# A change to a kernel

A Trainium2 kernel in raw Bass. Each change is traced through the code before it is run; then its result is given, and at the end why.

## The inputs

From the reference program:

~~~python
D_MODEL = 1024
BATCH = 1
SEQ = 512
DEPTH = 2
CHUNK = 64
N_MEM = 256
N_MIXERS = 4
EPS = 1e-6
ROPE_THETA = 10000.0
A_EXPAND = 128
A_HEADS = D_MODEL // A_EXPAND
A_KDIM = A_EXPAND
A_VDIM = D_MODEL // A_HEADS
A_WIDTH = A_HEADS * A_KDIM
B_KERNEL = 31
B_WIDTH = D_MODEL
C_HEAD_DIM = 64
C_Q_HEADS = D_MODEL // C_HEAD_DIM
C_GROUP = 8
C_KV_HEADS = C_Q_HEADS // C_GROUP
C_WINDOW = 128
C_WINDOW_CHUNKS = C_WINDOW // CHUNK
C_Q_WIDTH = C_Q_HEADS * C_HEAD_DIM
C_KV_WIDTH = C_KV_HEADS * C_HEAD_DIM
D_HEAD_DIM = 64
D_HEADS = D_MODEL // D_HEAD_DIM
D_WIDTH = D_HEADS * D_HEAD_DIM
D_QBLOCK = 128
X_HEADS = 4
X_HEAD_DIM = 128
X_WIDTH = X_HEADS * X_HEAD_DIM
MIX_WIDTH = D_MODEL
OUT_IN = MIX_WIDTH + X_WIDTH
A_IN = 4 * A_WIDTH + X_WIDTH
B_IN = 2 * B_WIDTH + X_WIDTH
C_IN = C_Q_WIDTH + 2 * C_KV_WIDTH + X_WIDTH
D_IN = 3 * D_WIDTH + D_HEADS + X_WIDTH
FFN_HIDDEN = -(-8 * D_MODEL // (3 * 256)) * 256
kernel_name = "hybrid_interleaved_streaming_trunk"
~~~

The reference program's inputs, by name, type and shape:

~~~text
x: float32 [1, 512, 1024]
mem: float32 [1, 256, 1024]
positions: int32 [1, 512]
norm_mix_g: float32 [2, 1024]
norm_ffn_g: float32 [2, 1024]
w_out: float32 [2, 1536, 1024]
xattn_w_kv: float32 [2, 1024, 1024]
ffn_w_gu: float32 [2, 1024, 5632]
ffn_w_down: float32 [2, 2816, 1024]
mem_norm_g: float32 [1024]
final_norm_g: float32 [1024]
a_w_in: float32 [1, 1024, 4608]
a_b_in: float32 [1, 4608]
a_lb_table: float32 [3, 1024]
a_onorm_g: float32 [1, 128]
b_w_in: float32 [1, 1024, 2560]
b_b_in: float32 [1, 2560]
b_dw_w: float32 [1, 31, 1024]
b_dw_b: float32 [1, 1024]
b_ln_g: float32 [1, 1024]
b_ln_b: float32 [1, 1024]
c_w_in: float32 [0, 1024, 1792]
c_b_in: float32 [0, 1792]
c_sinks: float32 [0, 16]
d_w_in: float32 [0, 1024, 3600]
d_b_in: float32 [0, 3600]
~~~

## The kernel

This version passes the check below. Parts that the changes do not touch are left out, as marked.

~~~python
from contextlib import ExitStack
import concourse.bass as bass
from concourse import mybir
F32 = mybir.dt.float32
F32R = mybir.dt.float32r
U32 = mybir.dt.uint32
ALU = mybir.AluOpType
ACT = mybir.ActivationFunctionType
AX_X = mybir.AxisListType.X
P = 128
EPS = 1e-6
CHUNK = 1024
def trunk(nc, x, mem, g_mix, g_ffn, w_out, w_kv, w_gu, w_down, g_mem, g_fin,
          a_w, a_b, a_lb, a_on, b_w, b_b, b_dw, b_dwb, b_lng, b_lnb, out):
    S, D = x.shape[1], x.shape[2]
# ... lines 16 to 21 left out
    NH = D // P
    FH = w_down.shape[1]
    FT = FH // P
    MIXT = KT + XH
# ... lines 26 to 42 left out
    sizes = [("kv0", 2 * XH), ("xq0", XH), ("val", 2 * GT), ("head", 3 * NH),
# ... lines 44 to 50 left out
    for name, n in (("kv0", XH), ("xq0", XH), ("head", 3 * NH), ("gu0", 2 * FT),
# ... lines 52 to 58 left out
    vec_rows, col, at = [], {}, 0
    for name, ap in (("mix0", g_mix[0]), ("mix1", g_mix[1]), ("ffn0", g_ffn[0]), ("ffn1", g_ffn[1]),
                     ("mem", g_mem), ("fin", g_fin), ("a_b", a_b[0]), ("lb0", a_lb[0]), ("lb1", a_lb[1]),
                     ("lb2", a_lb[2]), ("a_on", a_on[0])):
        n = ap.shape[0] // P
        vec_rows.append((0, at, ap.rearrange("(r c) -> r c", c=P), n))
        col[name] = at
# ... lines 66 to 69 left out
    for name, ap in (("b_b", b_b[0]), ("dwb", b_dwb[0]), ("lng", b_lng[0]), ("lnb", b_lnb[0])):
        n = ap.shape[0] // P
        vec_rows.append((1, at, ap.rearrange("(r c) -> r c", c=P), n))
        col[name] = base + at
# ... lines 74 to 81 left out
    col["dw"] = base
    NCOL = base + 2 * half
    with ExitStack() as ctx:
        where = [nc.sbuf_base + (-nc.sbuf_base) % 64]
        def place(name, shape, dt=F32, at=None):
# ... lines 87 to 94 left out
        def sem(name):
            return ctx.enter_context(nc.semaphore(name))
# ... lines 97 to 100 left out
        cst = place("cst", [P, NCOL])
        headc = place("headc", [P, 6, NH])
# ... lines 103 to 126 left out
        mixH = place("mixH", [P, MIXT, S], F32R)
        mixL = place("mixL", [P, MIXT, S], F32R)
# ... lines 129 to 134 left out
        gb = place("gb", [P, 2, S])
# ... lines 136 to 139 left out
        oinv = place("oinv", [P, S])
        mixt = place("mixt", [P, S])
# ... lines 142 to 176 left out
        ps = ctx.enter_context(nc.psum_tensor("ps", [P, 8, 512], F32))
# ... lines 178 to 185 left out
        m_ss, m_ms, m_inv, m_row = sem("m_ss"), sem("m_ms"), sem("m_inv"), sem("m_row")
        m_tr, m_g, m_hi, m_lo = sem("m_tr"), sem("m_g"), sem("m_hi"), sem("m_lo")
        lbc = sem("lbc")
        lbe = sem("lbe")
        x_tr = sem("x_tr")
        kv_done = sem("kv_done")
        x_upd = sem("x_upd")
        xg_ready, xg_hi, xg_lo = sem("xg_ready"), sem("xg_hi"), sem("xg_lo")
        sq_ready, sq_sum = sem("sq_ready"), sem("sq_sum")
        stat_done = sem("stat_done")
        ms_ready = sem("ms_ready")
        r_ready = sem("r_ready")
        xq_ready = sem("xq_ready")
        sc_done, mx_ready, p_exp, p_norm = sem("sc_done"), sem("mx_ready"), sem("p_exp"), sem("p_norm")
        p_inv = sem("p_inv")
        pt_done, pt_ready, xo_done, xo_hi, xo_lo = (sem("pt_done"), sem("pt_ready"), sem("xo_done"),
                                                    sem("xo_hi"), sem("xo_lo"))
        v_done = sem("v_done")
        hc_ready = sem("hc_ready")
        h_act = sem("h_act")
        k_ready = sem("k_ready")
# ... lines 207 to 213 stand in the diff
        act_step, act_lo = sem("act_step"), sem("act_lo")
        c_sig, c_u, c_uhi, c_ulo, c_tap, c_y = (sem("c_sig"), sem("c_u"), sem("c_uhi"), sem("c_ulo"), sem("c_tap"),
                                                sem("c_y"))
        c_dw, c_diag, c_pe = sem("c_dw"), sem("c_diag"), sem("c_pe")
        k_free, q_free = sem("k_free"), sem("q_free")
        c_sum = sem("c_sum")
        c_mid_pe, c_mid = sem("c_mid_pe"), sem("c_mid")
        c_cent, c_sq, c_sqs = sem("c_cent"), sem("c_sq"), sem("c_sqs")
        c_mu, c_var, c_less = sem("c_mu"), sem("c_var"), sem("c_less")
# ... lines 223 to 229 stand in the diff
            return 5 if r == KT - 1 else 2 + r % 2
        def turn_bank(layer, h):
            return 6 if layer and h == XH - 1 else 4
        def at_chunk(base, i=0, k=0):
            return base + i * k, base // 2 + i * (k // 2), base % 2
        @block.sync
        def _(sp):
            def fetch(n, source, shape):
                num, par = n
                if not isinstance(source.offset, int):
                    sp.lower_val(source.offset * 4)
                if not (isinstance(num, int) and num < 2):
                    sp.wait_ge(lo_ready, num - 1)
                sp.dma_start(raw[:, par, :].rearrange("p (k c) -> p k c", c=shape), source).then_inc(landed[par], 16)
            def columns(w, c0):
                return w.rearrange("(k p) c -> p k c", p=P)[:, :, bass.ds(c0, P)]
            def rows(w, k0, c0):
                return w.rearrange("(k p) c -> p k c", p=P)[:, bass.ds(k0, 2), c0:c0 + 512]
            sp.dma_start(mrow[:, :, :], mem[0].rearrange("(t p) d -> p t d", p=P)).then_inc(s_mem, 16)
            for c in range(2 * XH):
# ... lines 250 to 258 left out
            for layer in range(2):
                if layer == 0:
# ... lines 261 to 266 left out
                    n = first["head"]
                    with sp.Fori(0, NH // 2) as i:
# ... lines 269 to 305 left out
        def _(pool):
            step = [0]
            def link(ins):
                step[0] += 1
                ins.then_inc(s_pool, 1)
                pool.wait_ge(s_pool, step[0])
# ... lines 312 to 317 left out
            for lv in range(1, MASKED):
                L = 1 << (lv - 1)
                nb = P // (2 * L)
                odd = mask[:, lv, :].rearrange("p (n two l) -> p n two l", two=2, l=L)[:, :, 1, :]
# ... lines 322 to 327 left out
            def sum_squares(norm, k0, k1):
                for k in range(max(k0, 1), k1):
# ... lines 330 to 332 left out
                    nc.gpsimd.tensor_tensor(sqsum[:, :], sqsum[:, :], sq[:, k % 2, :], ALU.add).then_inc(sq_sum, 1)
            def lo(base, i=0, k=0):
                num, half, par = at_chunk(base, i, k)
                pool.wait_ge(hi_ready, num + 1)
                nc.gpsimd.tensor_tensor(wL[:, par, :], raw[:, par, :], wH[:, par, :].bitcast(F32),
                                        ALU.subtract).then_inc(lo_ready, 1)
# ... lines 339 to 342 left out
            n = first["head"]
            pool.wait_ge(lo_ready, n + 2)
            with pool.Fori(0, 3 * NH // 2) as i:
# ... lines 346 to 349 left out
            for m in range(0, KT, KT // 2):
                pool.wait_ge(m_hi, KT + m + KT // 2)
                nc.gpsimd.tensor_tensor(memL[:, m:m + KT // 2, :], memN[:, m:m + KT // 2, :],
                                        memH[:, m:m + KT // 2, :].bitcast(F32), ALU.subtract).then_inc(m_lo, KT // 2)
# ... lines 354 to 357 left out
            def sum_tile(k):
# ... lines 359 to 361 left out
                nc.gpsimd.tensor_tensor(ysum[:, :], (y[:, 0, :] if k == 1 else ysum[:, :]), y[:, k, :],
                                        ALU.add).then_inc(c_sum, 1)
            def centre_tile(k):
                pool.wait_ge(c_mid, 1)
                pool.wait_ge(c_sum, k)
                nc.gpsimd.tensor_tensor(y[:, k, :], y[:, k, :], mid[:, :], ALU.subtract).then_inc(c_cent, 1)
            def square_sum(k):
# ... lines 369 to 371 left out
                nc.gpsimd.tensor_tensor(sqsum[:, :], (square_slot(0) if k == 1 else sqsum[:, :]), square_slot(k),
                                        ALU.add).then_inc(c_sqs, 1)
            def diagonals(r):
# ... lines 375 to 378 left out
                for dg, weights, at in ((dH, cst, col["dw"]), (dL, dwl, 0)):
                    w = weights[:, at:at + TAPS * KT].rearrange("p (t k) -> p t k", k=KT)[:, TAPS - n:, r:r + 1]
                    ins = nc.gpsimd.tensor_tensor(dg[:, 0:n, :], ident[:, :].unsqueeze(1).broadcast_to([P, n, P]),
                                                  w.broadcast_to([P, n, P]), ALU.mult)
                ins.then_inc(c_diag, 1)
            diagonals(0)
            for r in range(KT):
# ... lines 386 to 399 left out
                nc.gpsimd.tensor_tensor(upL[:, :], upad[:, :], upH[:, :].bitcast(F32), ALU.subtract).then_inc(c_ulo, 1)
# ... lines 401 to 409 left out
        def _(act):
            def hi(base, i=0, k=0):
                num, half, par = at_chunk(base, i, k)
                if isinstance(num, int) and num >= NCH:
                    return
                act.wait_ge(landed[par], half * 16 + 16)
                if not isinstance(num, int) or num >= 2:
# ... lines 417 to 461 left out
            def attn_out(layer, h):
                a = XH * layer + h
                act.wait_ge(xo_done, a + 1)
                nc.scalar.activation(mixH[:, KT + h, :], ps[:, turn_bank(layer, h), :], ACT.Copy).then_inc(xo_hi, 1)
# ... lines 466 to 477 left out
                nc.scalar.activation(memH[:, k, :], memN[:, k, :], ACT.Copy).then_inc(m_hi, 1)
            act.wait_ge(lbc, 3 + NLB)
            nc.scalar.activation(small[:, 16:16 + NLB * NH], small[:, 16:16 + NLB * NH], ACT.Exp).then_inc(lbe, 1)
            for c in range(2 * XH):
                hi(first["kv0"] + c + 2)
                prep(0, c)
            for layer in range(2):
                if layer == 0:
                    n = first["xq0"]
                    for c in range(XH):
                        hi(n + c + 2)
                        if c == 0:
                            root(0)
                        act.wait_ge(tile_free, tile0["xq0"] + c + 1)
                        b = col["a_b"] + 4 * KT + c
                        nc.scalar.activation(xq[:, c, :], evt[:, c % 2, :], ACT.Identity, bias=cst[:, b:b + 1]).then_inc(xq_ready, 1)
                    n = first["val"]
                    for h in range(XH):
                        attn_exp(0, h)
                        hi(n + 2 * h + 2)
# ... lines 498 to 528 stand in the diff
                        b = col["b_b"] + 2 * KT + c
                        nc.scalar.activation(xq[:, c, :], xgt[:, c % 2, :], ACT.Identity, bias=cst[:, b:b + 1]).then_inc(xq_ready, 1)
                    def square(k):
                        act.wait_ge(c_cent, k + 1)
                        if k >= 4:
                            act.wait_ge(c_sqs, max(k - 4, 1))
                        nc.scalar.activation(square_slot(k), y[:, k, :], ACT.Square).then_inc(c_sq, 1)
                    for r in range(KT):
                        for pos, kind, c in rounds[r]:
                            hi(first["mix1"] + pos + 2)
                            if kind == "gate" and r > XH:
                                attn_pt(1, r - XH - 1)
                            if kind == "K":
                                act.wait_ge(chunk_done, first["mix1"] + pos + 1)
                                nc.scalar.activation(KTs[1][:, c, :], ps[:, 6, 0:M], ACT.Copy).then_inc(k_free, 1)
                            if kind == "V" and c == XH - 1:
                                act.wait_ge(chunk_done, first["mix1"] + pos + 1)
                                nc.scalar.activation(VMs[1][:, :, :], ps[:, 4:4 + MT, :], ACT.Copy).then_inc(kv_done, 1)
                            if kind == "value":
                                if r == 0:
                                    root(2)
# ... lines 550 to 552 left out
                                b = col["b_b"] + KT + r
                                nc.scalar.activation(gate[:, :], evt[:, 0, :], ACT.Sigmoid, bias=cst[:, b:b + 1]).then_inc(c_sig, 1)
# ... lines 555 to 559 left out
                                nc.scalar.activation(upH[:, :], upad[:, :], ACT.Copy).then_inc(c_uhi, 1)
                                if r > XH:
                                    attn_out(1, r - XH - 1)
                                if r >= XH:
                                    attn_exp(1, r - XH)
                                if r == XH:
                                    act.wait_ge(c_mid_pe, 1)
                                    nc.scalar.activation(mid[:, :], ps[:, 5, :], ACT.Copy, scale=1.0 / (MID * P)).then_inc(c_mid, 1)
                                for k in centre[r]:
                                    square(k)
                def swish(k0, k1):
                    for k in range(k0, k1):
                        act.wait_ge(c_norm, k + 2)
                        if k >= 2:
                            act.wait_ge(mix_lo, NH + k - 1)
                        nc.scalar.activation(evt[:, k % 2, :], xgt[:, k % 2, :], ACT.Silu,
                                             scale=cst[:, col["lng"] + k:col["lng"] + k + 1],
                                             bias=cst[:, col["lnb"] + k:col["lnb"] + k + 1]).then_inc(c_act, 1)
                        act.wait_ge(c_act, k + 2)
                        nc.scalar.activation(mixH[:, k, :], evt[:, k % 2, :], ACT.Copy).then_inc(mix_hi, 1)
                n = first[f"out{layer}"]
# ... lines 581 to 589 stand in the diff
                        swish(0, 2)
                    hi(n + c + 2)
                    if layer == 1 and c == 0:
                        attn_pt(1, XH - 1)
                        attn_out(1, XH - 1)
                        act.wait_ge(c_norm, 1)
                        nc.scalar.activation(rsd[:, :], msq[:, :], ACT.Sqrt).then_inc(c_act, 1)
                    if layer == 1 and c == 1:
                        swish(2, 6)
                    if layer == 1 and c == 2:
                        swish(6, KT)
                    for k in {NG - 1: (0, 1), NG: (2, 3), 2 * NG - 1: range(GT, KT)}.get(c, ()):
                        prep(2 * layer + 1, k)
                def ffn(b, i):
                    j = b + i
                    hi(first[f"gu{layer}"] + 2 * b + 2, i, 2)
                    if b == 0:
                        root(2 * layer + 1)
                    act.wait_ge(tile_free, tile0[f"gu{layer}"] + 2 * j + 1)
                    if b or layer:
                        act.wait_ge(act_step, 2 * (FT * layer + j) - 1)
# ... lines 611 to 645 left out
        def _(dve):
# ... lines 647 to 652 left out
            def lo(base, i=0, k=0):
                num, half, par = at_chunk(base, i, k)
                if isinstance(num, int) and num >= NCH:
                    return
                dve.wait_ge(hi_ready, num + 1)
                V.tensor_tensor(wL[:, par, :], raw[:, par, :], wH[:, par, :].bitcast(F32),
                                ALU.subtract).then_inc(lo_ready, 1)
            def gain(norm, k):
                done = KT * norm + k
                if norm == 4:
                    dve.wait_ge(x_upd, done + 1)
                    V.tensor_scalar(yT[:, k, :], xT[:, k, :], cst[:, col["fin"] + k:col["fin"] + k + 1], None,
                                    ALU.mult).then_inc(f_y, 1)
# ... lines 666 to 671 left out
                V.tensor_scalar(xgt[:, k % 2, :], xT[:, k, :], cst[:, col[name] + k:col[name] + k + 1], None,
                                ALU.mult).then_inc(xg_ready, 1)
            def gain_lo(norm, k):
# ... lines 675 to 677 left out
                V.tensor_tensor(xgL[:, k, :], xgt[:, k % 2, :], xgH[:, k, :].bitcast(F32),
                                ALU.subtract).then_inc(xg_lo, 1)
            def renew(norm, ks):
                for k in ks:
                    V.tensor_tensor(xT[:, k, :], ps[:, k, :], xT[:, k, :], ALU.add).then_inc(x_upd, 1)
# ... lines 683 to 686 left out
            def mean_square(norm):
                dve.wait_ge(stat_done, norm + 1)
                if norm in (0, 4):
                    link(V.tensor_scalar(small[:, 64:64 + ST], ps[:, 7 if norm else 3, 0:ST], 1.0 / D, EPS, ALU.mult, ALU.add))
                    ins = V.reciprocal(small[:, 64:64 + ST], small[:, 64:64 + ST])
# ... lines 692 to 694 left out
                link(V.tensor_scalar(msq[:, :], ps[:, 4 if norm == 2 else 2, :], 1.0 / D, EPS, ALU.mult, ALU.add))
                V.reciprocal(msq[:, :], msq[:, :]).then_inc(ms_ready, 1)
            def scaled(par):
                return V.tensor_tensor(evt[:, par, :], ps[:, par, :], rinv[:, :], ALU.mult)
            def attn_max(layer, h):
# ... lines 700 to 702 left out
                V.tensor_scalar(small[:, 80:80 + ST], small[:, 88:88 + ST], -XSCALE, None,
                                ALU.mult).then_inc(mx_ready, 1)
            def attn_norm(layer, h):
                a = XH * layer + h
                dve.wait_ge(p_exp, a + 1)
                if layer:
                    V.reciprocal(small[:, 92:92 + ST], small[:, 84:84 + ST]).then_inc(p_inv, 1)
                    return
                link(V.reciprocal(small[:, 92:92 + ST], small[:, 84:84 + ST]))
                V.tensor_tensor(prob[:, :, :], prob[:, :, :],
                                small[:, 92:92 + ST].unsqueeze(2).broadcast_to([P, ST, M]),
                                ALU.mult).then_inc(p_norm, 1)
            def attn_lo(layer, h):
                a = XH * layer + h
                dve.wait_ge(xo_hi, a + 1)
                V.tensor_tensor(mixL[:, KT + h, :], ps[:, turn_bank(layer, h), :], mixH[:, KT + h, :].bitcast(F32),
                                ALU.subtract).then_inc(xo_lo, 1)
            dve.wait_ge(m_ss, MT)
            link(V.tensor_scalar(small[:, 2:2 + MT], small[:, 0:MT], 1.0 / D, EPS, ALU.mult, ALU.add))
            V.reciprocal(small[:, 2:2 + MT], small[:, 2:2 + MT]).then_inc(m_ms, 1)
            dve.wait_ge(s_tr, 1)
            V.tensor_copy(cst[:, :], ps[:, 3, 0:NCOL]).then_inc(s_cst, 1)
            dve.wait_ge(m_inv, 1)
            for t in range(MT):
                V.tensor_scalar(mrow[:, t, :], mrow[:, t, :], small[:, 4 + t:5 + t], None, ALU.mult).then_inc(m_row, 1)
# ... lines 728 to 730 left out
            for k in range(KT):
                dve.wait_ge(m_tr, k + 1)
                V.tensor_scalar(memN[:, k, :], ps[:, 4 + k % 4, 0:M], cst[:, col["mem"] + k:col["mem"] + k + 1],
                                None, ALU.mult).then_inc(m_g, 1)
                dve.wait_ge(m_hi, k + 1)
                V.tensor_tensor(memL[:, k, :], memN[:, k, :], memH[:, k, :].bitcast(F32),
                                ALU.subtract).then_inc(m_lo, 1)
            table = [cst[:, col[f"lb{r}"]:col[f"lb{r}"] + NH] for r in range(NLB)]
            shifted = small[:, 16:16 + NLB * NH].rearrange("p (r h) -> p r h", h=NH)
            top = small[:, 8:8 + NH]
            link(V.tensor_tensor(top, table[0], table[1], ALU.max))
            link(V.tensor_tensor(top, top, table[2], ALU.max))
            for r in range(NLB):
                link(V.tensor_tensor(shifted[:, r, :], table[r], top, ALU.subtract))
            dve.wait_ge(lbe, 1)
            link(V.tensor_tensor(top, shifted[:, 0, :], shifted[:, 1, :], ALU.add))
            link(V.tensor_tensor(top, top, shifted[:, 2, :], ALU.add))
            link(V.reciprocal(top, top))
            link(V.tensor_tensor(headc[:, 4, :], shifted[:, 0, :], top, ALU.mult))
            link(V.tensor_scalar(headc[:, 5, :], headc[:, 4, :], -1.0, 1.0, ALU.mult, ALU.add))
            link(V.tensor_copy(headc[:, 0:4, :], cst[:, col["a_b"]:col["a_b"] + 4 * NH].rearrange("p (k h) -> p k h", h=NH)))
            link(V.tensor_copy(dwh[:, :], cst[:, col["dw"]:col["dw"] + TAPS * KT]))
            V.tensor_tensor(dwl[:, :], cst[:, col["dw"]:col["dw"] + TAPS * KT], dwh[:, :].bitcast(F32), ALU.subtract).then_inc(c_dw, 1)
# ... lines 754 to 765 left out
            for layer in range(2):
                if layer == 0:
# ... lines 768 to 779 left out
                    for h in range(XH):
# ... lines 781 to 785 left out
                        if c % GT == GT - 1:
                            dve.wait_ge(chunk_done, n + c + 1)
                            for t in range(ST):
                                V.scalar_tensor_tensor(out=val[:, t, 512 * (c // GT):512 * (c // GT + 1)], in0=ps[:, t, :],
                                                       scalar=small[:, 68 + t:69 + t],
                                                       in1=vbias[:, 512 * (c // GT):512 * (c // GT + 1)],
                                                       op0=ALU.mult, op1=ALU.add).then_inc(v_done, 1)
                        attn_lo(0, h)
                    def sums(lv):
                        o = sum(S >> m for m in range(1, lv))
                        return tb[:, o:o + (S >> lv)]
                    def level(lv, h, q):
                        if lv == 0:
                            dve.wait_ge(s_zero, 1)
                        else:
                            dve.wait_ge(lv_taken, h * LV + lv)
                        dve.wait_ge(lv_done, h * LV + lv + 1)
                        A, B = qb[:, q, :], kb[:, q, :]
                        if lv == 0:
                            V.tensor_tensor(A, A, fb[:, q, :], ALU.mult).then_inc(lv_ready, 1)
                        elif lv <= 8:
                            L = 1 << (lv - 1)
                            nb = S // (2 * L)
                            T = (fb[:, q, :] if lv == 1 else sums(lv - 1)).rearrange("p (n two) -> p n two", two=2)
                            Ao = A.rearrange("p (n two l) -> p n two l", two=2, l=L)[:, :, 1, :]
                            Be = B.rearrange("p (n two l) -> p n two l", two=2, l=L)[:, :, 0, :]
                            V.tensor_tensor(Ao, Ao, T[:, :, 0:1].broadcast_to([P, nb, L]), ALU.mult)
                            ins = V.tensor_tensor(Be, Be, T[:, :, 1:2].broadcast_to([P, nb, L]), ALU.mult)
                            if lv <= 7:
                                ins = V.tensor_tensor(sums(lv), T[:, :, 0], T[:, :, 1], ALU.mult)
                            ins.then_inc(lv_ready, 1)
                        bank = ps[:, 6 + lv % 2, :]
                        if lv < MASKED:
                            V.copy_predicated(att_view(0, ST * P + P, ST), mask[:, lv, :].bitcast(U32).unsqueeze(1).broadcast_to([P, ST, P]),
                                              bank.rearrange("p (b t) -> p b t", t=P)).then_inc(lv_taken, 1)
                        elif lv == MASKED:
                            V.tensor_copy(att_view(P, 2 * (S + P), 2), bank[:, 0:2 * P].rearrange("p (b t) -> p b t", t=P)).then_inc(lv_taken, 1)
                        else:
# ... lines 824 to 845 stand in the diff
                            dve.wait_ge(h_act, 3 * h - 3)
                        V.tensor_scalar(hc[:, q, :].unsqueeze(2), headc[:, :, bass.ds(h, 1)], 1.0, None, ALU.mult).then_inc(hc_ready, 1)
                        if b == 0:
                            dve.wait_ge(xq_ready, XH)
                            dve.wait_ge(v_done, 2 * ST)
# ... lines 851 to 860 stand in the diff
                                dve.wait_ge(h_act, 3 * h + j - 1)
                            dve.wait_ge(chunk_done, first["head"] + 3 * h + j + 1)
                            scaled((b + j) % 2).then_inc(tile_free, 1)
                            if b == 0 and j == 1:
                                forget(h, q)
                        V.tensor_scalar(vh[:, q, :, :], val[:, :, bass.ds(h * P, P)], 1.0, None, ALU.mult).then_inc(k_ready, 1)
                    def forget(h, q):
                        dve.wait_ge(hc_ready, h + 1)
                        dve.wait_ge(h_act, 3 * h + 1)
# ... lines 870 to 880 stand in the diff
                        for t in range(t0, t1):
                            w = cst[:, col["dw"] + t * KT + r:col["dw"] + t * KT + r + 1]
                            u = upad[:, t:t + S]
                            if t == 0:
                                b = col["dwb"] + r
                                ins = V.tensor_scalar(y[:, r, :], u, w, cst[:, b:b + 1], ALU.mult, ALU.add)
                            elif t == 1:
                                ins = V.tensor_scalar(y2[:, :], u, w, None, ALU.mult)
                            else:
                                dve.wait_ge(c_tap, tapped[0] - 1)
                                to = y2[:, :] if t % 2 else y[:, r, :]
                                ins = V.scalar_tensor_tensor(out=to, in0=u, scalar=w, in1=to, op0=ALU.mult, op1=ALU.add)
                            ins.then_inc(c_tap, 1)
                            tapped[0] += 1
                    def add_taps(r):
                        dve.wait_ge(c_tap, tapped[0])
                        dve.wait_ge(c_pe, r + 1)
                        V.tensor_tensor(y[:, r, :], ps[:, tap_bank(r), :], y[:, r, :], ALU.add).then_inc(c_y, 1)
                    mean_square(2)
                    dve.wait_ge(r_ready, 3)
                    dve.wait_ge(silu_ready, FT)
                    dve.wait_ge(s_zero, 2)
                    for r in range(KT):
# ... lines 904 to 918 left out
                        b = col["b_b"] + r
                        V.scalar_tensor_tensor(out=upad[:, PAD:PAD + S], in0=evt[:, 1, :], scalar=cst[:, b:b + 1],
                                               in1=gate[:, :], op0=ALU.add, op1=ALU.mult).then_inc(c_u, 1)
# ... lines 922 to 932 left out
                        V.tensor_tensor(y[:, r, :], y[:, r, :], y2[:, :], ALU.add).then_inc(c_tap, 1)
                        tapped[0] += 1
                        for pos, kind, c in rounds[r]:
                            if kind == "q":
# ... lines 937 to 939 left out
                                V.tensor_tensor(xgt[:, c % 2, :], ps[:, 7, :], rinv[:, :], ALU.mult).then_inc(q_free, 1)
                def less(k):
                    V.tensor_tensor(y[:, k, :], y[:, k, :], mu[:, :], ALU.subtract).then_inc(c_less, 1)
                def mixed_lo(k):
                    dve.wait_ge(mix_hi, k + 1)
                    V.tensor_tensor(mixL[:, k, :], evt[:, k % 2, :], mixH[:, k, :].bitcast(F32),
                                    ALU.subtract).then_inc(mix_lo, 1)
                def normed(k0, k1):
                    for k in range(k0, k1):
                        if k >= 2:
                            dve.wait_ge(c_act, k)
                        dve.wait_ge(c_less, k + 1)
                        V.tensor_tensor(xgt[:, k % 2, :], y[:, k, :], rsd[:, :], ALU.mult).then_inc(c_norm, 1)
                        if k + 3 < KT:
                            less(k + 3)
                        if k >= 1:
                            mixed_lo(k - 1)
                n = first[f"out{layer}"]
                NG = MIXT // 2
                for c in range(2 * NG):
# ... lines 960 to 972 stand in the diff
                        dve.wait_ge(c_sum, KT - 2)
                        V.tensor_tensor(ysum[:, :], ysum[:, :], y[:, KT - 1, :], ALU.add).then_inc(c_sum, 1)
                        dve.wait_ge(c_sum, KT - 1)
                        dve.wait_ge(c_sq, KT - 1)
                        V.tensor_tensor(y[:, KT - 1, :], y[:, KT - 1, :], mid[:, :], ALU.subtract).then_inc(c_cent, 1)
                        dve.wait_ge(c_sq, KT)
                        dve.wait_ge(c_sqs, KT - 2)
                        V.tensor_tensor(sqsum[:, :], sqsum[:, :], square_slot(KT - 1), ALU.add).then_inc(c_sqs, 1)
                        dve.wait_ge(c_mu, 1)
                        link(V.scalar_tensor_tensor(out=mu[:, :], in0=ps[:, 5, :], scalar=1.0 / D, in1=mid[:, :],
                                                    op0=ALU.mult, op1=ALU.subtract))
                        link(V.tensor_tensor(msq[:, :], mu[:, :], mu[:, :], ALU.mult))
                        dve.wait_ge(c_var, 1)
                        link(V.scalar_tensor_tensor(out=msq[:, :], in0=ps[:, 4, :], scalar=1.0 / D, in1=msq[:, :],
                                                    op0=ALU.mult, op1=ALU.subtract))
                        link(V.tensor_scalar(msq[:, :], msq[:, :], 0.0, EPS, ALU.max, ALU.add))
                        V.reciprocal(msq[:, :], msq[:, :]).then_inc(c_norm, 1)
                        less(0)
                        attn_lo(1, XH - 1)
                    if layer == 1 and c == 1:
# ... lines 993 to 1008 left out
                def ffn(b, i):
# ... lines 1010 to 1012 left out
                    if b == 0:
                        mean_square(2 * layer + 1)
                        dve.wait_ge(r_ready, 2 * layer + 2)
                        if layer == 0:
                            dve.wait_ge(h_act, 3 * NH)
# ... lines 1018 to 1028 left out
                    V.tensor_tensor(xgt[:, 1, :], evt[:, 1, :], xgt[:, 0, :], ALU.mult).then_inc(act_step, 1)
                    dve.wait_ge(act_step, 2 * m + 1)
                    V.tensor_scalar(actH[:, bass.ds(j, 1), :], xgt[:, 1, :].unsqueeze(1), 1.0, None, ALU.mult).then_inc(act_step, 1)
                    dve.wait_ge(act_step, 2 * m + 2)
                    V.tensor_tensor(actL[:, bass.ds(j, 1), :], xgt[:, 1, :].unsqueeze(1), actH[:, bass.ds(j, 1), :].bitcast(F32),
                                    ALU.subtract).then_inc(act_lo, 1)
# ... lines 1035 to 1058 left out
            for t in range(ST):
                V.tensor_scalar(orow[:, t, 0:GT * P].rearrange("p (k c) -> p k c", c=P), ps[:, 0:GT, t * P:(t + 1) * P],
                                small[:, 68 + t:69 + t], None, ALU.mult).then_inc(f_row, 1)
        @block.tensor
        def _(pe):
# ... lines 1064 to 1068 left out
            def tile_chunk(base, number, i=0, k=0, other=None, width=S, between=None, ready=None, bank=None):
                num, half, par = at_chunk(base, i, k)
                H, L = other or (xgH, xgL)
                if number is not None and (not isinstance(number, int) or number >= 2):
# ... lines 1073 to 1186 left out
            for layer in range(2):
# ... lines 1188 to 1193 left out
                if layer == 0:
                    n = first["val"]
                    pe.wait_ge(tile_free, tile0["head"])
# ... lines 1197 to 1219 left out
                    def level(lv, h, q, first_head):
                        if lv == 0:
                            pe.wait_ge(k_ready, h + 1)
                            pe.wait_ge(h_act, 3 * h + 2)
                            if not first_head:
                                pe.wait_ge(lv_taken, h * LV)
                        else:
                            pe.wait_ge(lv_ready, h * (LV - 1) + lv)
                        bank = ps[:, 6 + lv % 2, :]
                        A, B = qb[:, q, :], kb[:, q, :]
                        if lv < MASKED:
                            for b in range(ST):
                                f = slice(b * P, (b + 1) * P)
                                ins = mm(bank[:, f], B[:, f], A[:, f], start=True, stop=True)
                        elif lv == MASKED:
                            for b in range(2):
                                ins = mm(bank[:, b * P:(b + 1) * P], B[:, 2 * b * P:(2 * b + 1) * P],
                                         A[:, (2 * b + 1) * P:(2 * b + 2) * P], start=True, stop=True)
                        else:
                            for b in range(2):
                                ins = mm(bank[:, 2 * b * P:2 * (b + 1) * P], B[:, b * P:(b + 1) * P], A[:, 2 * P:4 * P],
                                         start=True, stop=True)
                        ins.then_inc(lv_done, 1)
# ... lines 1243 to 1249 stand in the diff
                    def head_stat(h, first_head):
                        pe.wait_ge(o_sq, h + 1)
                        if not first_head:
                            pe.wait_ge(o_ms, h)
# ... lines 1254 to 1260 stand in the diff
                            head_values(h - 1, 1 - b % 2, b == 1)
                    def head(b, i=0, k=0):
                        h = b + i * k
# ... lines 1264 to 1274 stand in the diff
                        for pos, kind, c in rounds[r]:
                            num = first["mix1"] + pos
                            if kind in ("gate", "value"):
                                bank = int(kind == "value")
                                tile_chunk(num, tile0["mix1"] + 2 * r + bank, bank=bank, ready=2 if num == first["mix1"] else None)
                                if pos == 0:
                                    stat(2)
                                if kind == "gate" and r:
                                    tile_taps(r - 1)
                                if kind == "gate" and r > XH:
                                    if r == XH + 1:
                                        pe.wait_ge(c_mid, 1)
                                    attn_turn(1, r - XH - 1)
                                if kind == "value" and r > XH:
                                    attn_values(1, r - XH - 1)
                            elif kind == "V":
                                if c == 0:
                                    pe.wait_ge(ms_ready, 3)
                                memory_values(num, c)
                            else:
# ... lines 1295 to 1314 left out
                for c, (g, kp) in enumerate(out_order[layer]):
# ... lines 1316 to 1318 left out
                    if layer == 0 and c < 3:
                        beside = lambda p: places(4 * c + p, NH, NH)
                    if layer == 0 and c == 3:
                        beside = lambda p: head_stat(NH - 1, False) if p == 0 else None
# ... lines 1323 to 1330 left out
                    def mixed(kk):
                        if kp < KT // 2:
                            pe.wait_ge(mix_lo, NH * layer + 2 * kp + kk + 1)
                        return mixH[:, 2 * kp + kk, :], mixL[:, 2 * kp + kk, :]
# ... lines 1335 to 1348 left out
                def hidden_at(base, i):
                    return lambda kk: tuple(a[:, bass.ds(i * 4 + base + kk, 1), :].rearrange("p a s -> p (a s)") for a in (actH, actL))
# ... lines 1351 to 1393 left out
~~~

## The check

Each version is built for the chip and then run in the instruction-level simulator with its race detector on. The run must end, and the outputs must be finite and agree with the reference within bounds. A version can fail by a data race, a semaphore race, a deadlock, NaN or inf, wrong values, a read of memory that it has not written, or a refusal by the build. The simulator fills memory that was never written with NaN and refuses most reads of bytes that still belong to an earlier tile.

## Change 1, to the kernel above

~~~diff
--- before.py
+++ after.py
@@ -207,7 +207,7 @@
         lv_ready, lv_done, lv_taken = sem("lv_ready"), sem("lv_done"), sem("lv_taken")
         t_ready = sem("t_ready")
         o_done, o_sq, o_stat, o_ms, o_inv = sem("o_done"), sem("o_sq"), sem("o_stat"), sem("o_ms"), sem("o_inv")
-        o_step = sem("o_step")
+        o_gated, o_pre, o_mul, o_hi = sem("o_gated"), sem("o_pre"), sem("o_mul"), sem("o_hi")
         mix_lo = sem("mix_lo")
         mix_hi = sem("mix_hi")
         silu_ready = sem("silu_ready")
@@ -223,7 +223,7 @@
         c_act, c_norm = sem("c_act"), sem("c_norm")
         f_y, f_tr, f_row, f_row2, s_out = sem("f_y"), sem("f_tr"), sem("f_row"), sem("f_row2"), sem("s_out")
         block = ctx.enter_context(nc.Block())
-        HEADS_LOOP = (NH - 2) // 2
+        HEADS_LOOP = (NH - 4) // 2
         def square_slot(k):
             return (sq if k % 4 < 2 else xgt)[:, k % 2, :]
         def tap_bank(r):
@@ -498,31 +498,34 @@
                         attn_pt(0, h)
                         hi(n + 2 * h + 3)
                         attn_out(0, h)
-                    def head_out(h):
+                    def head_squares(h):
                         act.wait_ge(o_done, h + 1)
                         nc.scalar.activation(osq[:, :], ps[:, 4, :], ACT.Square).then_inc(o_sq, 1)
+                    def head_root(h):
                         act.wait_ge(o_ms, h + 1)
                         nc.scalar.activation(oinv[:, :], oinv[:, :], ACT.Sqrt).then_inc(o_inv, 1)
                     def head(b, i=0, k=0):
                         h, q = b + i * k, b % 2
+                        if b >= 3:
+                            head_root(h - 3)
                         if b >= 2:
-                            head_out(h - 2)
+                            head_squares(h - 2)
                         for j, (func, dst, c) in enumerate(((ACT.Sigmoid, fb, 1), (ACT.Silu, qb, 0), (ACT.Silu, gb, 3))):
                             hi(first["head"] + 3 * b + j + 2, i, 3 * k)
                             if b >= 2 and j == 0:
                                 act.wait_ge(lv_taken, (h - 1) * LV)
                             if b >= 2 and j == 2:
-                                act.wait_ge(mix_lo, h - 1)
+                                act.wait_ge(o_gated, h - 1)
                             if j == 0:
                                 act.wait_ge(hc_ready, h + 1)
                             act.wait_ge(tile_free, tile0["head"] + 3 * h + j + 1)
                             nc.scalar.activation(dst[:, q, :], evt[:, (b + j) % 2, :], func,
                                                  bias=hc[:, q, c:c + 1]).then_inc(h_act, 1)
-                    head(0)
-                    head(1)
+                    for h in range(4):
+                        head(h)
                     with act.Fori(0, HEADS_LOOP) as i:
-                        head(2, i, 2)
-                        head(3, i, 2)
+                        head(4, i, 2)
+                        head(5, i, 2)
                 else:
                     def query_bias(c):
                         act.wait_ge(q_free, c + 1)
@@ -581,9 +584,12 @@
                 NG = MIXT // 2
                 for c in range(2 * NG):
                     if layer == 0 and c == 0:
-                        head_out(NH - 2)
+                        head_root(NH - 3)
+                        head_squares(NH - 2)
                     if layer == 0 and c == 3:
-                        head_out(NH - 1)
+                        head_root(NH - 2)
+                        head_squares(NH - 1)
+                        head_root(NH - 1)
                     if layer == 1 and c == 0:
                         square(KT - 1)
                     if layer == 1 and c == 1:
@@ -824,22 +830,39 @@
                             V.tensor_copy(att[:, 0:2, 2 * P:4 * P], bank.rearrange("p (b t) -> p b t", t=2 * P)).then_inc(lv_taken, 1)
                     def att_view(offset, step, count):
                         return bass.AP(tensor=att[:, :, :].tensor, offset=offset, ap=[[ST * S, P], [step, count], [1, P]])
-                    def out_ms(h):
+                    def out_gate(h, q, first_head):
+                        dve.wait_ge(o_done, h + 1)
+                        dve.wait_ge(h_act, 3 * h + 3)
+                        if not first_head:
+                            dve.wait_ge(mix_lo, h)
+                        V.scalar_tensor_tensor(out=mixt[:, :], in0=ps[:, 4, :], scalar=cst[:, col["a_on"]:col["a_on"] + 1],
+                                               in1=gb[:, q, :], op0=ALU.mult, op1=ALU.mult).then_inc(o_gated, 1)
+                    def out_ms(h, first_head):
                         dve.wait_ge(o_stat, h + 1)
-                        V.tensor_scalar(oinv[:, :], ps[:, 5, :], 1.0 / P, EPS, ALU.mult, ALU.add).then_inc(o_step, 1)
-                        dve.wait_ge(o_step, 4 * h + 1)
+                        if not first_head:
+                            dve.wait_ge(o_mul, h)
+                        V.tensor_scalar(oinv[:, :], ps[:, 5, :], 1.0 / P, EPS, ALU.mult, ALU.add).then_inc(o_pre, 1)
+                        dve.wait_ge(o_pre, h + 1)
                         V.reciprocal(oinv[:, :], oinv[:, :]).then_inc(o_ms, 1)
-                    def out_split(h, q):
-                        dve.wait_ge(o_inv, h + 1)
-                        V.tensor_tensor(mixt[:, :], ps[:, 4, :], oinv[:, :], ALU.mult).then_inc(o_step, 1)
-                        dve.wait_ge(o_step, 4 * h + 2)
-                        V.scalar_tensor_tensor(out=mixt[:, :], in0=mixt[:, :], scalar=cst[:, col["a_on"]:col["a_on"] + 1],
-                                               in1=gb[:, q, :], op0=ALU.mult, op1=ALU.mult).then_inc(o_step, 1)
-                        dve.wait_ge(o_step, 4 * h + 3)
-                        V.tensor_scalar(mixH[:, bass.ds(h, 1), :], mixt[:, :].unsqueeze(1), 1.0, None, ALU.mult).then_inc(o_step, 1)
-                        dve.wait_ge(o_step, 4 * h + 4)
-                        V.tensor_tensor(mixL[:, bass.ds(h, 1), :], mixt[:, :].unsqueeze(1),
-                                        mixH[:, bass.ds(h, 1), :].bitcast(F32), ALU.subtract).then_inc(mix_lo, 1)
+                    def out_split(h, step):
+                        if step == 0:
+                            dve.wait_ge(o_inv, h + 1)
+                            dve.wait_ge(o_gated, h + 1)
+                            V.tensor_tensor(mixt[:, :], mixt[:, :], oinv[:, :], ALU.mult).then_inc(o_mul, 1)
+                        if step == 1:
+                            dve.wait_ge(o_mul, h + 1)
+                            V.tensor_scalar(mixH[:, bass.ds(h, 1), :], mixt[:, :].unsqueeze(1), 1.0, None, ALU.mult).then_inc(o_hi, 1)
+                        if step == 2:
+                            dve.wait_ge(o_hi, h + 1)
+                            V.tensor_tensor(mixL[:, bass.ds(h, 1), :], mixt[:, :].unsqueeze(1),
+                                            mixH[:, bass.ds(h, 1), :].bitcast(F32), ALU.subtract).then_inc(mix_lo, 1)
+                    def beside_level(lv, h, b):
+                        if b >= 3 and lv < 3:
+                            out_split(h - 3, lv)
+                        if b >= 2 and lv == 7:
+                            out_gate(h - 2, b % 2, b == 2)
+                        if b >= 2 and lv == 9:
+                            out_ms(h - 2, b == 2)
                     def head(b, i=0, k=0):
                         h, q = b + i * k, b % 2
                         if b >= 2:
@@ -851,10 +874,7 @@
                         for j in range(3):
                             for lv in range(4 * j, min(4 * j + 4, LV)) if b else ():
                                 level(lv, h - 1, 1 - q)
-                                if b >= 2 and lv == 0:
-                                    out_ms(h - 2)
-                                if b >= 2 and lv == 2:
-                                    out_split(h - 2, q)
+                                beside_level(lv, h, b)
                                 if lv == 5:
                                     forget(h, q)
                             if 3 * b + j >= 2:
@@ -870,11 +890,11 @@
                         V.tensor_scalar(fb[:, q, :], fb[:, q, :], hc[:, q, 5:6], hc[:, q, 4:5], ALU.mult, ALU.add).then_inc(t_ready, 1)
                         dve.wait_ge(t_ready, h + 1)
                         V.tensor_scalar(kb[:, q, :], fb[:, q, :], -1.0, 1.0, ALU.mult, ALU.add)
-                    head(0)
-                    head(1)
+                    for h in range(4):
+                        head(h)
                     with dve.Fori(0, HEADS_LOOP) as i:
-                        head(2, i, 2)
-                        head(3, i, 2)
+                        head(4, i, 2)
+                        head(5, i, 2)
                 else:
                     tapped = [0]
                     def taps(r, t0, t1):
@@ -960,13 +980,14 @@
                     if layer == 0 and c < 3:
                         for lv in range(4 * c, min(4 * c + 4, LV)):
                             level(lv, NH - 1, (NH - 1) % 2)
-                            if lv == 0:
-                                out_ms(NH - 2)
-                            if lv == 2:
-                                out_split(NH - 2, NH % 2)
+                            beside_level(lv, NH, NH)
                     if layer == 0 and c == 3:
-                        out_ms(NH - 1)
-                        out_split(NH - 1, (NH - 1) % 2)
+                        for step in range(3):
+                            out_split(NH - 2, step)
+                        out_gate(NH - 1, (NH - 1) % 2, False)
+                        out_ms(NH - 1, False)
+                        for step in range(3):
+                            out_split(NH - 1, step)
                     if layer == 1 and c == 0:
                         add_taps(KT - 1)
                         dve.wait_ge(c_y, KT)
@@ -1243,7 +1264,7 @@
                     def head_values(h, q, first_head):
                         pe.wait_ge(lv_taken, (h + 1) * LV)
                         if not first_head:
-                            pe.wait_ge(mix_lo, h)
+                            pe.wait_ge(o_gated, h)
                         for t in range(ST):
                             ins = mm(ps[:, 4, t * P:S], vh[:, q, t, :], att[:, t, t * P:S], start=(t == 0), stop=(t == ST - 1))
                         ins.then_inc(o_done, 1)
@@ -1254,7 +1275,7 @@
                         mm(ps[:, 5, :], ones[:, :], osq[:, :], start=True, stop=True).then_inc(o_stat, 1)
                     def places(place, h, b):
                         if b >= 2 and place == 0:
-                            head_stat(h - 2, b == 2 and isinstance(h, int))
+                            head_stat(h - 2, b == 2)
                         if b >= 1 and place < LV:
                             level(place, h - 1, 1 - b % 2, b == 1)
                         if b >= 1 and place == 11:
@@ -1264,11 +1285,11 @@
                         for j in range(3):
                             tile_chunk(first["head"] + 3 * b + j, tile0["head"] + 3 * h + j, i, 3 * k,
                                        between=lambda kt: places(4 * j + kt // 2, h, b) if kt % 2 else None)
-                    head(0)
-                    head(1)
+                    for h in range(4):
+                        head(h)
                     with pe.Fori(0, HEADS_LOOP) as i:
-                        head(2, i, 2)
-                        head(3, i, 2)
+                        head(4, i, 2)
+                        head(5, i, 2)
                 else:
                     pe.wait_ge(tile_free, tile0["mix1"])
                     for r in range(KT):
~~~

### Trace

1. Hunks in order.
 - Semaphores: `o_step` becomes `o_gated, o_pre, o_mul, o_hi`.
 - `HEADS_LOOP` goes from (8-2)//2=3 to (8-4)//2=2. ACT, DVE and PE peel heads 0-3 and loop bodies b=4,5.
 - ACT: `head_out` is split into `head_squares` (reads bank 4, writes `osq`) and `head_root` (`oinv`). The root runs one head later. The `gb` wait goes from `mix_lo` to `o_gated`.
 - ACT tail: c==0 runs root(5), squares(6). c==3 runs root(6), squares(7), root(7).
 - DVE: new `out_gate` reads bank 4 and `gb` into `mixt`. `out_ms` reads bank 5. `out_split` is in three steps and no longer reads PSUM. `beside_level` places them.
 - DVE tail: c==3 runs split(6), gate(7), ms(7), split(7).
 - PE: `head_values` waits on `o_gated`, and the `first_head` test of `head_stat` becomes `b == 2`.

2. Loop coverage. With i=0,1 and k=2, bodies 4 and 5 give h=4,5 then 6,7, so heads 0-7 run once each. Parity q=b%2 is kept. Chunk base 3*b with stride 3k=6 keeps `base % 2` constant per body. `b == 2` now means h=2 exactly, so `head_stat(0, True)` skips `o_ms` only for head 0. The bodies b>=3 all use the waiting form.

3. Steady state, b=4, h=4. ACT runs `head_root(1)`, waiting `o_ms` >= 2. DVE raised that in `out_ms(1)` at lv 9 of head 3. Then `head_squares(2)` waits `o_done` >= 3, raised by `head_values(2)` at place 11 of PE head 3. DVE lv 0 runs `out_split(1,0)`, waiting `o_inv` >= 2 from that root. At lv 1 and 2 the split ends and `mix_lo` becomes 2. At lv 7 `out_gate(2)` waits `mix_lo` >= 2, and at lv 9 `out_ms(2)` waits `o_mul` >= 2 and `o_stat` >= 3. Nothing here waits on a later item.

4. Is `mixt` or `oinv` overwritten too soon? `out_gate(h)` has `dve.wait_ge(mix_lo, h)`, so the last reader of head h-1's `mixt` has finished. `out_ms(h)` has `dve.wait_ge(o_mul, h)`, so the multiply that read `oinv` is complete. The in-place chain uses `o_gated`, `o_mul`, `o_hi` before each dependent read. The Trainium skill warns that VectorE's drain does not make a same-engine read-after-write safe; these semaphores cover that.

5. Is `osq` overwritten while PE still reads it? The old ACT order waited `o_ms` of the same head. Now `head_squares(h-2)` follows `head_root(h-3)`, whose `act.wait_ge(o_ms, h - 2)` in effect implies `o_stat` >= h-2, so the matmul on the previous `osq` is complete. The tail pairs root(5)/squares(6) and root(6)/squares(7) keep this.

6. Is `gb[q]` overwritten early? ACT j==2 of head h waits `o_gated` >= h-1, which is `out_gate(h-2)` complete. DVE reaches that gate at lv 7, needing only `h_act` >= 3h+1 from `forget` at lv 5, which is ACT's j==0. No cycle.

7. Bank 4 rewritten by PE. `head_values(h)` used to wait `mix_lo`, which covered both the square and the DVE reads. `o_gated` >= h covers the DVE read of head h-1. The ACT read is covered because PE passed `head_stat(h-1)` at place 0 of the same trip, with `pe.wait_ge(o_sq, h + 1)` in its own numbering. Both readers are finished before place 11.

8. ACT and DVE both reading bank 4. Formerly the multiply from bank 4 waited `o_inv`, which follows the square of the same head. `out_gate` has no wait on `o_sq` or `o_inv` of its head: only `o_done`, `h_act`, `mix_lo`. Can the two reads overlap in the loop? At lv 7 of head h, DVE has already waited `lv_done` for head h-1. PE issues those levels after `head_stat(h-2)`, which waited `o_sq` >= h-1. So the square of h-2 precedes the gate of h-2. The loop is ordered, though only indirectly.

9. The tail for head 6: c==0 calls `places(..., NH, NH)`, so `head_stat(6)` is at place 0 before `level(0, 7)`. The same chain orders square(6) before gate(6) at lv 7.

10. The tail for head 7, c==3. DVE: `out_split(6, ...)` waits `o_inv` >= 7, then `out_gate(7)` waits `o_done` >= 8, `h_act` >= 24, `mix_lo` >= 7. ACT: `head_root(6)` raises `o_inv` to 7, then `head_squares(7)` waits `o_done` >= 8. `o_inv`=7 lies before the square in ACT's order, so it says nothing about its completion. `head_stat(7)` on PE, which waits `o_sq` >= 8, is awaited by DVE only in `out_ms(7)`, after the gate. The levels of head 7 all finished earlier, in c<3, and cannot carry `o_sq`=8.

11. So the ACT `Square` of `ps[:, 4, :]` and the DVE `scalar_tensor_tensor` on `ps[:, 4, :]` have no order, in the same bank and all four quadrants. Could timing separate them? If `o_done` 8 is early, ACT starts right after its Sqrt while DVE still has three 512-wide ops, so the square may finish first. If `o_done` 8 arrives last, both start on the same increment and overlap. No printed line selects the first case. Data values alone do not suffer in program terms, as both only read, but the Trainium skill's PSUM page says two engines on one bank and quadrant collide, reads against reads included.

12. Could the tail deadlock instead? DVE needs `o_inv` 7, which needs `o_ms` 7 from lv 9 in c==2. root(7) needs `o_ms` 8, which needs `o_stat` 8 from PE at c==3, p==0, which needs `o_sq` 8 from ACT. `head_stat(7)` also needs `o_ms` >= 7, already raised. That closes. `mix_lo` 6 now arrives in c==0 at lv 2 and 7 in c==3, so `mixed` could stall if a chunk with kp=2 came at c==0. `out_order` is left out, so nothing rests on it.

13. Values and operands. (o·a_on·g)·oinv equals the old product apart from rounding. `out_gate` has one PSUM input and one SBUF input, within the one-PSUM-input rule for VectorE. `mixt` is written by `out_gate` before `out_split` step 0 reads it.

14. Weighing: the loop, buffers and counts close. The one opening is the unordered ACT/DVE pair on bank 4 for the last head. It rests on the checker treating two reads of one PSUM bank as a conflict; if it looks only for pairs with a write, or timing keeps them apart, the version would pass. The forecast is a PSUM bank conflict between `head_squares(NH - 1)` and `out_gate(NH - 1, ...)`, with real doubt.

Verdict before the run: it fails with a data race (chance of passing: 42 in 100).

### Result

The version failed with a data race.

~~~text
PsumBankConflict: PSUM bank conflict (core 0): DVE READ(ps) and the earlier Activation READ(ps) both use PSUM bank 4, partitions 0-31, and nothing orders them: the earlier instruction is Activation instruction #163 and engine DVE is only synchronized with Activation instructions through #162.
Prior Instruction I-1262 : ACT Activation wait:S[o_done]>=8 out=[dt.float32@osq_84_set:[[512, 128], [1, 512]]] in=[dt.float32@ps_set+2048:[[4096, 128], [1, 512]], 0, 1, 0] func=ActivationFunctionType.Square  update:S[o_sq]++1
Current Instruction I-2849 : DVE TensorScalarPtr wait:S[mix_lo]>=7 out=[dt.float32@mixt_86_set:[[512, 128], [1, 512]]] in=[dt.float32@ps_set+2048:[[4096, 128], [1, 512]], dt.float32@cst_52_set+108:[[401, 128], [1, 1]], dt.float32@gb_81_set+512:[[1024, 128], [1, 512]]] op0=AluOpType.mult reverse0=False op1=AluOpType.mult reverse1=False apply_transpose=False is_tensor_scalar_addr=False is_scalar_tensor_tensor=True is_tensor_tensor_scan=False negate_second_output=False  update:S[o_gated]++1
~~~

## Trying a fix

Steps 10 and 11 found this fault: DVE's `out_gate(7)`, released by `mix_lo` >= 7, reads bank 4 with no order against ACT's #163, the `Square` waiting `o_done` >= 8; DVE knows ACT only through #162. The gate must wait for its own head's `o_sq`.

~~~diff
--- before.py
+++ after.py
@@ -833,4 +833,5 @@
                     def out_gate(h, q, first_head):
                         dve.wait_ge(o_done, h + 1)
+                        dve.wait_ge(o_sq, h + 1)
                         dve.wait_ge(h_act, 3 * h + 3)
                         if not first_head:
~~~

The gate of every head now follows the completed square of that head, so the two bank 4 reads cannot overlap. In the loop the level chain already implies the wait. In the tail, ACT's square needs only `o_ms` 7 and `o_done` 8, neither of which needs gate 7, so no cycle appears. The remaining risk is a second fault behind the first, likely in left-out projection lines that reuse banks 4 and 5. Chance of passing: 87 in 100.

The patched version passed the check.

The pass confirms that the added `o_sq` wait orders the two reads of bank 4 and closes no cycle; the feared second fault did not show. The patched version was not run on a chip. The patch cures the fault. It gives up only the gate's overlap with its own head's square, which the bank rule forbids, and keeps the whole change. The older `o_done` wait of `out_gate` is now redundant but harmless.

## Why change 1 failed

The rule that decides the case is in the message and in the Trainium skill's PSUM page alike: two engines on one bank and quadrant conflict, reads included. The original kernel was protected because its bank 4 multiply waited for `o_inv` of the same head, which ACT raised after that head's Square. On a chip overlapping reads raise `PSUM_COLLISION` and mostly return wrong data, so an overlap would do harm; its timing here was not run.

The trace in hindsight. The forecast was right, and by the real cause. Step 10 decided it, and steps 8 and 9 hold: the report falls on head 7, while the level chain orders the earlier heads.

The result settles the doubt of steps 11 and 14: the checker does treat two reads of one bank as a conflict, and no timing excused the pair. The possible stall in step 12 rested on the left-out `out_order`. The patched version ran to its end with the same `mix_lo` placement, so it does not occur.

To carry over. When a PSUM read is moved ahead of a wait that used to cover it, check each instance, the peeled and tail ones too, for an order against every other engine that reads or writes the same bank and quadrant. An order that the loop supplies through other work, here PE's levels, can be missing for the last head.
